# A change to a kernel

A Trainium2 kernel in raw Bass. Each change is traced through the code before it is run; then its result is given, and at the end why.

## The inputs

From the reference program:

~~~python
D_MODEL = 1024
BATCH = 1
SEQ = 256
DEPTH = 1
GDN_HEADS = 8
GDN_DK = 128
GDN_DV = 128
GDN_CONV = 4
GDN_CHUNK = 64
MLA_HEADS = 8
MLA_Q_RANK = 384
MLA_KV_RANK = 256
MLA_NOPE = 128
MLA_ROPE = 64
MLA_V = 128
ROPE_THETA = 10000.0
Q_BLOCK = 128
D_FF = 2816
FFN_CONV = 3
EPS = 1e-6
SPLIT_SIZES = (
    3 * GDN_HEADS * GDN_DK if GDN_DK == GDN_DV else 2 * GDN_HEADS * GDN_DK + GDN_HEADS * GDN_DV,
    GDN_HEADS * GDN_DV,
    GDN_HEADS,
    GDN_HEADS,
    MLA_Q_RANK,
    MLA_KV_RANK,
    MLA_ROPE,
    D_MODEL,
    D_MODEL,
)
D_IN = sum(SPLIT_SIZES)
SSD_EXPAND = 2
SSD_D_INNER = SSD_EXPAND * D_MODEL
SSD_HEAD_DIM = 64
SSD_N_HEADS = SSD_D_INNER // SSD_HEAD_DIM
SSD_N_GROUPS = 4
SSD_D_STATE = 128
SSD_CONV = 4
SSD_CHUNK = 128
SSD_CONV_DIM = SSD_D_INNER + 2 * SSD_N_GROUPS * SSD_D_STATE
ATT_HEAD_DIM = 64
ATT_N_HEADS = D_MODEL // ATT_HEAD_DIM
ATT_N_KV = 4
ATT_WINDOW = 128
ATT_BLOCK = 128
ATT_SCALE = ATT_HEAD_DIM ** -0.5
ROPE_THETA_2 = 500000.0
def setup_inputs(seed=0):
    out = dict(first_inputs(seed))
    for name, value in second_inputs(seed + 1).items():
        if name != "x":
            out[name + "_2"] = value
    return out
def setup_inputs(seed=0):
    import zlib
    import numpy as np
    out = dict(_drawn_inputs(seed))
    spreads = {}
    factors = {'mla_q_norm_g': 5.277,
     'mla_kv_norm_g': 2.962,
     'conv_b_2': 3.19,
     'ssd_norm_g_2': 3.843,
     'q_norm_g_2': 7.802,
     'k_norm_g_2': 8.0,
     'sinks_2': 52.976,
     'norm2_g_2': 2.867,
     'b_router_group_2': 7.979,
     'b_router_expert_2': 5.308}
    for name, (base, spread) in spreads.items():
        noise = np.random.default_rng([zlib.crc32(name.encode()), seed]).standard_normal(out[name].shape)
        drawn = base * np.exp(spread * noise) if base else spread * noise
        out[name] = __import__('jax').numpy.asarray(drawn.astype(out[name].dtype))
    for name, factor in factors.items():
        out[name] = (out[name] * factor).astype(out[name].dtype)
    return out
~~~

## The kernel

This version passes the check below. Parts that the changes do not touch are left out, as marked.

~~~python
from contextlib import ExitStack
import numpy as np
import concourse.bass as bass
from concourse import mybir
F32 = mybir.dt.float32
I32 = mybir.dt.int32
U32 = mybir.dt.uint32
ALU = mybir.AluOpType
ACT = mybir.ActivationFunctionType
AX = mybir.AxisListType
P = 128
SEQ = 256
TT = SEQ // P
D = 1024
KD = D // P
# ... lines 16 to 19 left out
LEVELS = 7
# ... lines 21 to 23 left out
D_FF = 2816
KF = D_FF // P
# ... lines 26 to 39 left out
assert GROUPS >= 2 * SEQ // CAP
RING = 6
SLOT = 2048
COLS = dict(norm_mix=8, conv_qkv=96, gdn_norm=1, mla_q=3, mla_kv=2, norm_ffn=8, conv_ffn=132,
# ... lines 44 to 51 stand in the diff
        out[name] = (at, n)
        at += n
    return out, at
# ... lines 55 to 60 stand in the diff
         + [("w_o_gdn", i, 2048) for i in range(4)] + [("w_o_mla", i, 2048) for i in range(4)]
         + [("w_out", i, 2048) for i in range(4)]
         + [("w_up", i, 2048) for i in range(22)] + [("w_down", i, 1408) for i in range(16)]
         + [("w_xbc2", i, 2048) for i in range(12)] + [("w_z2", i, 2048) for i in range(8)]
         + [("w_att2", i, 2048) for i in range(6)] + [("w_gates2", i, 2048) for i in range(8)]
         + [("w_ssd_out2", i, 2048) for i in range(8)] + [("w_attn_out2", i, 2048) for i in range(4)]
         + [("w_out2", i, 2048) for i in range(4)])
# ... lines 68 to 73 left out
def build(nc, A, out):
    ctx = ExitStack()
    with ctx:
        sems = {}
        def S(name):
            if name not in sems:
                sems[name] = ctx.enter_context(nc.semaphore(name))
            return sems[name]
# ... lines 82 to 85 left out
        col_sb, row_sb, con_sb = sb("col_sb", [P, NCOL]), sb("row_sb", [P, NROW]), sb("con_sb", [P, NCON])
        w_ab, w_dt, w_rt = sb("w_ab", [P, KD, 16]), sb("w_dt", [P, KD, 32]), sb("w_rt", [P, KD, 72])
        pos_sb = sb("pos_sb", [P, TT], I32)
        xT, hT = sb("xT", [P, KD, SEQ]), sb("hT", [P, KD, SEQ])
        def col(name, i=0, n=1):
            at = COL_AT[name][0] + i
            return col_sb[:, at:at + n]
# ... lines 93 to 98 left out
        ident, upto, before, ones = con("ident"), con("upto"), con("before"), con("ones")
        levels = con("level").rearrange("p (s i) -> p s i", s=LEVELS)
        eps = con("eps")
# ... lines 102 to 112 left out
        sq = sb("sq", [P, 2048])
        qkvT = area(0, 24, SEQ)
        ffT = area(0, KF, SEQ)
        mergedT = area(2048, KD, SEQ)
# ... lines 117 to 148 left out
        merged2T = area(6144, KD, SEQ)
# ... lines 150 to 166 left out
        cv, rs, tmp = (scratch[:, 1024 * n:1024 * n + 1024].rearrange("p (a b) -> p a b", a=2) for n in range(3))
# ... lines 168 to 196 left out
        def bank_free(*key):
            return free_sem[number(*key) % 8]
        def used(*key):
            return number(*key) // 8 + 1
        def counter():
            seen = {}
            def nth(name, more=1):
                seen[name] = seen.get(name, 0) + more
                return seen[name]
            return nth
        mask_at = CON_AT["level"][0]
        expert_slots = ([wide[:, n, :] for n in range(2, 8)] + [con_sb[:, mask_at:mask_at + SLOT]]
                        + [ring[(len(UNITS) + n) % RING][:, :] for n in range(RING)] + [wide[:, n, :] for n in range(2)])
        SLOTS = len(expert_slots)
        over_slots = [hT[:, :, :].rearrange("p k t -> p (k t)"), sq[:, :], scratch[:, 0:SLOT]]
# ... lines 212 to 224 left out
        def _(pe):
# ... lines 226 to 233 left out
                unit_product.append(None)
                pe.wait_ge(landed[u % RING], 16 * (u // RING + 1))
                return ring[u % RING]
# ... lines 237 to 256 stand in the diff
                unit_read()
            def to_tokens(key, name, src):
                w = take_unit(name).rearrange("p (k n) -> p k n", k=KD)
                b = new(key)
                pe.wait_ge(bank_free(key), used(key) - 1)
                for t in range(TT):
                    for k in range(KD):
                        m = mm(b[:, t * 256:(t + 1) * 256], src[:, k, t * P:(t + 1) * P], w[:, k, :],
# ... lines 265 to 280 stand in the diff
                total = kt * units_per_tile
                for j in range(tiles):
                    for h in range(units_per_tile):
# ... lines 284 to 300 stand in the diff
            b = new("gcum")
            pe.wait_ge(bank_free("gcum"), used("gcum") - 1)
            mm(b[:, 0:PROB], upto, glog, start=True, stop=True).then_inc(product_ready, 1)
            for i in range(8):
# ... lines 305 to 307 left out
                mm(b[:, :], ones, sq[:, (i % 2) * 512:(i % 2 + 1) * 512], start=True, stop=True).then_inc(product_ready, 1)
            for c in range(TT):
                for hq in range(2):
                    b = new("vt", c * 2 + hq)
                    pe.wait_ge(bank_free("vt", c * 2 + hq), used("vt", c * 2 + hq) - 1)
                    for p in range(4):
                        m = nc.tensor.transpose(b[:, p * P:(p + 1) * P], qkvT[:, 16 + hq * 4 + p, c * P:(c + 1) * P],
                                                ident)
                    m.then_inc(product_ready, 1)
            gates = iter(range(12))
            def fill_gate():
                i = next(gates, None)
                if i is not None:
                    to_features(("gates", i), "w_gates", hT)
            pe.wait_ge(S("l2_normed"), nth("l2_normed", 8))
            for hq in range(2):
                b = new("kt", hq)
                pe.wait_ge(bank_free("kt", hq), used("kt", hq) - 1)
                for p in range(4):
                    m = nc.tensor.transpose(b[:, p * P:(p + 1) * P], qkvT[:, 8 + hq * 4 + p, 0:P], ident)
                m.then_inc(product_ready, 1)
            for q in range(4):
                c, h0 = q // 2, (q % 2) * 4
                cs = slice(c * P, (c + 1) * P)
# ... lines 332 to 389 left out
            for q in range(4):
                pe.wait_ge(bank_free("YT", LEVELS - 1, q), used("YT", LEVELS - 1, q))
# ... lines 392 to 399 left out
            for hq in range(2):
                pe.wait_ge(bank_free("kt", hq), used("kt", hq))
# ... lines 402 to 437 left out
            for hp in range(4):
# ... lines 439 to 441 left out
                mm(b[:, :], ones, sq[:, hp * 512:(hp + 1) * 512], start=True, stop=True).then_inc(product_ready, 1)
# ... lines 443 to 453 left out
            mm(b[:, 0:SEQ], con("swap"), latT[:, 5, :], start=True, stop=True).then_inc(product_ready, 1)
# ... lines 455 to 486 left out
            for g in range(2):
# ... lines 488 to 490 left out
                mm(b[:, :], con("swap"), cv[:, g, :], start=True, stop=True).then_inc(product_ready, 1)
# ... lines 492 to 541 left out
            def fill_o_gdn(h):
                if h % 2 == 0:
                    to_features(("o_gdn", h // 2), "w_o_gdn", oaT)
            attention("mla", HEADS, mla_parts, lambda h, t: v_tok[:, t, h * P:(h + 1) * P], sc1, PT1, fill_o_gdn)
            for h in range(HEADS):
# ... lines 547 to 569 stand in the diff
            def fill2():
                key = next(fills, None)
                if key is not None:
                    to_tokens(key, "w_att2", hT)
# ... lines 574 to 576 left out
            mm(b[:, 0:64], upto, dA, start=True, stop=True).then_inc(product_ready, 1)
            for i in range(12):
                pe.wait_ge(bank_free("xbc", i), used("xbc", i))
            for c in range(TT):
                for j in range(4):
                    b = new("xt", c, j)
                    pe.wait_ge(bank_free("xt", c, j), used("xt", c, j) - 1)
                    for p in range(4):
                        m = nc.tensor.transpose(b[:, p * P:(p + 1) * P], xbcT[:, j * 4 + p, c * P:(c + 1) * P], ident)
# ... lines 586 to 588 left out
            for g in range(SSD_GROUPS):
                m = nc.tensor.transpose(b[:, g * P:(g + 1) * P], xbcT[:, 16 + g, 0:P], ident)
# ... lines 591 to 649 left out
            for j in range(4):
                b = new("qt2", j)
                pe.wait_ge(bank_free("qt2", j), used("qt2", j) - 1)
                for p in range(4):
                    tile, t = j * 2 + p // 2, p % 2
                    m = nc.tensor.transpose(b[:, p * P:(p + 1) * P], qkv_tok[:, t, tile * P:(tile + 1) * P], ident)
                m.then_inc(product_ready, 1)
            for j in range(2):
                b = new("kt2", j)
                pe.wait_ge(bank_free("kt2", j), used("kt2", j) - 1)
                for p in range(4):
                    kv, t = j * 2 + p // 2, p % 2
                    m = nc.tensor.transpose(b[:, p * P:(p + 1) * P], kdup[:, t, kv, :], ident)
# ... lines 663 to 670 left out
            def fill_gates2(h):
                if h % 3 == 1 and h < 15:
                    to_features(("gates2", 3 + h // 3), "w_gates2", hT)
# ... lines 674 to 677 left out
                pe.wait_ge(bank_free("ynt", n), used("ynt", n))
            for i in range(4):
                split_features(("o_ssd", i), "w_ssd_out2", ysT, 16, 1)
            for h in range(A_HEADS):
# ... lines 682 to 693 stand in the diff
                    pe.wait_ge(bank_free("h2t", t * 2 + j), used("h2t", t * 2 + j) - 1)
                    for p in range(4):
                        m = nc.tensor.transpose(b[:, p * P:(p + 1) * P], hT[:, j * 4 + p, t * P:(t + 1) * P], ident)
# ... lines 697 to 701 left out
            mm(b[:, 0:64], ones, oh[:, 0, :], start=True, stop=False)
            mm(b[:, 0:64], ones, oh[:, 1, :], start=False, stop=True)
            mm(b[:, 64:128], before, oh[:, 0, :], start=True, stop=True)
            mm(b[:, 128:192], ones, oh[:, 0, :], start=True, stop=False)
            m = mm(b[:, 128:192], before, oh[:, 1, :], start=False, stop=True)
# ... lines 707 to 710 left out
            mm(b[0:1, 0:P], rtx[:, 512:513], ident, start=True, stop=True).then_inc(product_ready, 1)
            for key, c0 in (("d_row", 384), ("g_row", 388)):
                b = new(key)
                pe.wait_ge(bank_free(key), used(key) - 1)
                for k in range(2):
                    for t in range(TT):
                        m = mm(b[:, k * SEQ + t * P:k * SEQ + (t + 1) * P],
                               rt[:, t, c0 + k:c0 + k + 1].to_broadcast([P, P]), ident, start=True, stop=True)
# ... lines 719 to 747 left out
            def turn(r, n):
# ... lines 749 to 751 left out
                nc.tensor.transpose(b[:, 0:P], hid[:, n, :], ident).then_inc(product_ready, 1)
# ... lines 753 to 810 left out
                out_of_hidden(r, 1)
            for n in range(4):
                scatter(GROUPS - 1, n)
# ... lines 814 to 829 stand in the diff
            def overflow(k, r):
                number_of = sp.value_load(be_row[0:1, r:r + 1], min_val=0, max_val=EXPERTS)
                expert_of = sp.value_load(be_row[0:1, P + r:P + r + 1], min_val=0, max_val=EXPERTS - 1)
                sp.dma_start(over_slots[k], A[KINDS[k]][bass.ds(expert_of, 1), :, :].rearrange("a p n -> (a p) n"),
                             cond=(number_of < EXPERTS)).then_inc(over_landed[k], 16)
            ring0 = 7
            for u, (name, r, e) in enumerate(EXPERT_UNITS):
                if u == 0:
                    sp.wait_ge(product_ready, made("o_swa", 0))
                elif ring0 <= u < ring0 + RING:
                    sp.wait_ge(product_ready, unit_product[U0 - RING + u - ring0] + 1)
                elif u == ring0 + RING:
                    sp.wait_ge(S("merged"), 8)
                elif u >= SLOTS:
                    if u == SLOTS:
                        sp.wait_ge(bank_free("be"), used("be"))
# ... lines 846 to 848 left out
                    sp.wait_ge(product_ready, made(READER[before_name], before_r, 1))
                    if u % OWN == (SLOTS + OWN - 1) % OWN:
                        overflow(KINDS.index(before_name), before_r + 1)
                sp.dma_start(expert_slots[u % SLOTS], A[name][e]).then_inc(expert_landed[u % SLOTS], 16)
            for u in range(len(EXPERT_UNITS), SLOTS + 3 * OWN * (GROUPS - 1), OWN):
                before_name, before_r, _ = EXPERT_UNITS[u - SLOTS]
                sp.wait_ge(product_ready, made(READER[before_name], before_r, 1))
                overflow(KINDS.index(before_name), before_r + 1)
            for n in range(4):
                sp.wait_ge(bank_free("scatter", GROUPS - 1, n), used("scatter", GROUPS - 1, n))
            sp.dma_start(out, xT[:, :, :]).then_inc(S("stored"), 16)
            sp.wait_ge(S("stored"), 16)
        @block.scalar
# ... lines 862 to 871 stand in the diff
                act.wait_ge(bank_free(key), used(key))
                A_(rs[:, 0, 0:SEQ], rs[:, 0, 0:SEQ], ACT.Exp, scale=-0.5).then_inc(S("rs_ready"), 1)
# ... lines 874 to 883 stand in the diff
            A_(sp_e, sp_t, ACT.Exp).then_inc(S("act_step"), 1)
            act.wait_ge(S("act_step"), nth("act_step"))
            A_(sp_e, sp_e, ACT.Ln, bias=ones[:, 0:1]).then_inc(S("sp_out"), 1)
            for i in range(3):
                act.wait_ge(product_ready, made("lat", i))
                A_(latT[:, 2 * i:2 * i + 2, :].rearrange("p k t -> p (k t)"), at("lat", i)[:, :],
                   ACT.Copy).then_inc(bank_free("lat", i), 1)
# ... lines 891 to 900 left out
            def l2_square(i):
                if i >= 2:
                    act.wait_ge(product_ready, made("l2", i - 2))
                A_(sq[:, (i % 2) * 512:(i % 2 + 1) * 512],
                   qkvT[:, 2 * i:2 * i + 2, :].rearrange("p k t -> p (k t)"), ACT.Square)\
# ... lines 906 to 909 left out
            for i in range(8):
# ... lines 911 to 915 left out
                A_(rs[:, i % 2, :], at(("l2", i))[:, :], ACT.Ln, bias=eps).then_inc(bank_free("l2", i), 1)
                act.wait_ge(bank_free("l2", i), used("l2", i))
                A_(rs[:, i % 2, :], rs[:, i % 2, :], ACT.Exp, scale=-0.5).then_inc(S("l2_root"), 1)
# ... lines 919 to 961 left out
            for hp in range(4):
                act.wait_ge(product_ready, made("oa", hp))
                A_(sq[:, hp * 512:(hp + 1) * 512], at(("oa", hp))[:, :], ACT.Square).then_inc(S("oa_squares"), 1)
            for hp in range(4):
# ... lines 966 to 968 left out
                A_(rs[:, hp % 2, :], at(("oan", hp))[:, :], ACT.Ln, bias=eps, scale=1.0 / P).then_inc(bank_free("oan", hp), 1)
                act.wait_ge(bank_free("oan", hp), used("oan", hp))
                A_(rs[:, hp % 2, :], rs[:, hp % 2, :], ACT.Exp, scale=-0.5).then_inc(S("oa_root"), 1)
# ... lines 972 to 976 left out
            A_(rs[:, 0, SEQ:512], at("latn")[:, SEQ:512], ACT.Ln, bias=eps, scale=1.0 / KV_RANK).then_inc(bank_free("latn"), 1)
            act.wait_ge(bank_free("latn"), used("latn"))
            A_(rs[:, 0, :], rs[:, 0, :], ACT.Exp, scale=-0.5).then_inc(S("lat_root"), 1)
# ... lines 980 to 995 left out
            def attention(name, heads, out_of, sink, sc, PT, fill):
# ... lines 997 to 1010 left out
                def weighed(h):
                    key = (name + "_o", h)
                    act.wait_ge(product_ready, made(key))
                    dst, src = out_of(h, at(key))
                    A_(dst, src, ACT.Copy).then_inc(bank_free(key), 1)
                for h in range(2):
                    exps(h)
                for h in range(heads):
                    if h + 2 < heads:
                        exps(h + 2)
                    fill(h)
                    turned(h)
                    if h >= 1:
# ... lines 1024 to 1039 stand in the diff
            A_(dt_e, dt_t, ACT.Exp).then_inc(S("act_step"), 1)
            act.wait_ge(S("act_step"), nth("act_step"))
            A_(dt_e, dt_e, ACT.Ln, bias=ones[:, 0:1]).then_inc(S("dt_out"), 1)
            for i in range(12):
                act.wait_ge(S("conv"), nth("conv"))
                for j in range(2):
                    m = A_(xbcT[:, 2 * i + j, :], cv[:, i % 2, j * SEQ:(j + 1) * SEQ], ACT.Silu,
                           bias=col("conv_b", 2 * i + j))
                m.then_inc(bank_free("xbc", i), 1)
# ... lines 1049 to 1086 left out
            for n in range(8):
# ... lines 1088 to 1098 left out
                A_(sq[:, 0:512], cv[:, n % 2, :], ACT.Square, accum_out=ssq[:, n:n + 1]).then_inc(S("act_step"), 1)
                act.wait_ge(S("act_step"), nth("act_step"))
                A_(ssq[:, n:n + 1], ssq[:, n:n + 1], ACT.Ln, bias=eps, scale=1.0 / 512).then_inc(S("act_step"), 1)
# ... lines 1102 to 1105 left out
            A_(qk_sq[:, :, :], qkv_tok[:, :, 0:QK_HEADS * A_DIM], ACT.Square).then_inc(S("qk_squares"), 1)
            act.wait_ge(S("qk_sums"), nth("qk_sums"))
            A_(qk_r, qk_ss, ACT.Ln, bias=eps, scale=1.0 / A_DIM).then_inc(S("act_step"), 1)
# ... lines 1109 to 1132 left out
            attention("swa", A_HEADS, swa_out, True, sc2, PT2, fill_gates2)
            for i in range(8):
                act.wait_ge(bank_free("gates2", i), used("gates2", i))
            for g in (gA, gB):
# ... lines 1137 to 1143 stand in the diff
                m = A_(rt[:, t, 72:80], rt[:, t, 0:8], ACT.Exp, bias=rt[:, t, 400:401], accum_out=rt[:, t, 401:402])
            m.then_inc(S("group_exp"), 1)
            for n in range(4):
                act.wait_ge(product_ready, made("h2t", n))
# ... lines 1148 to 1179 left out
        def _(dve):
            nth = counter()
            v = nc.vector
            def stt(dst, a, scalar, b, op0=ALU.mult, op1=ALU.mult):
                return v.scalar_tensor_tensor(out=dst, in0=a, scalar=scalar, in1=b, op0=op0, op1=op1)
            def tt(dst, a, b, op):
                return v.tensor_tensor(dst, a, b, op)
            def mul(dst, a, b):
                return v.tensor_tensor(dst, a, b, ALU.mult)
            def add(dst, a, b):
                return v.tensor_tensor(dst, a, b, ALU.add)
            def ts(dst, a, s1, s2=None, op0=ALU.mult, op1=None):
# ... lines 1192 to 1202 stand in the diff
                    for j in range(2):
                        w = col(name, (2 * i + j) * taps + taps - 1 - s_)
                        z = at(key)[:, j * SEQ:(j + 1) * SEQ - s_]
                        o = cv[:, i % 2, j * SEQ + s_:(j + 1) * SEQ]
                        m = ts(o, z, w) if s_ == 0 else stt(o, z, w, o, ALU.mult, ALU.add)
                    if s_ < taps - 1:
# ... lines 1209 to 1218 stand in the diff
            v3 = lambda ap: ap.rearrange("p (t n) -> p t n", t=TT)
            add(v3(z), pab[:, :, 0:8], rep(row("dt_bias"), TT, 8))
            v.tensor_copy(v3(bb), pab[:, :, 8:16]).then_inc(bank_free("ab"), 1)
# ... lines 1222 to 1226 left out
            stt(sp_t, z, 0.0, sp_e, ALU.max, ALU.add).then_inc(S("dve_step"), 1)
            dve.wait_ge(S("dve_step"), nth("dve_step"))
            stt(v3(glog), v3(sp_t), -1.0, rep(expA, TT, 8))
# ... lines 1230 to 1232 left out
            dve.wait_ge(S("late_loads"), nth("late_loads", 48))
            v.tensor_copy(pos_f, pos_sb[:, :]).then_inc(S("dve_step"), 1)
            dve.wait_ge(S("dve_step"), nth("dve_step"))
            for t in range(TT):
                m = ts(ang[:, t * 8:(t + 1) * 8], con("inv_freq"), pos_f[:, t:t + 1])
# ... lines 1238 to 1249 left out
            stt(red[:, 0:16], rnd[:, 0:16], -c1, ang, ALU.mult, ALU.add)
            stt(red[:, 16:32], rnd[:, 16:32], -c1, ang, ALU.mult, ALU.add).then_inc(S("dve_step"), 1)
            dve.wait_ge(S("dve_step"), nth("dve_step"))
            stt(red, rnd, -c2, red, ALU.mult, ALU.add).then_inc(S("dve_step"), 1)
            dve.wait_ge(S("dve_step"), nth("dve_step"))
            stt(red, rnd, -c3, red, ALU.mult, ALU.add).then_inc(S("dve_step"), 1)
# ... lines 1256 to 1268 left out
            for i in range(8):
                dve.wait_ge(S("l2_root"), nth("l2_root"))
                pair = qkvT[:, 2 * i:2 * i + 2, :].rearrange("p k t -> p (k t)")
                stt(pair, pair, float(P) ** -0.5 if i < 4 else 1.0, rs[:, i % 2, :]).then_inc(S("l2_normed"), 1)
# ... lines 1273 to 1281 left out
            for q in range(4):
                dve.wait_ge(S("decays"), nth("decays"))
                dec = quads(decay1[:, q, :])
                if q < 2:
                    v.tensor_copy(kds[:, q * 4:q * 4 + 4], dec[:, :, P - 1]).then_inc(S("dve_step"), 1)
                    dve.wait_ge(S("dve_step"), nth("dve_step"))
                    dve.wait_ge(product_ready, made("kt", q))
                    mul(kd[:, q * 4:q * 4 + 4, :], quads(at(("kt", q))[:, :]),
                                         b3(kds[:, q * 4:q * 4 + 4], 4, P)).then_inc(bank_free("kt", q), 1)
# ... lines 1291 to 1309 left out
            for q in range(4):
# ... lines 1311 to 1314 left out
                tt(TTr[:, q * 4:q * 4 + 4, :], rep(ident, 4, P), quads(BT[:, q % 2, :]), ALU.subtract).then_inc(S("dve_step"), 1)
# ... lines 1316 to 1319 left out
            for s_ in range(1, LEVELS):
# ... lines 1321 to 1323 left out
                for q in range(4):
                    four = slice(q * 4, q * 4 + 4)
                    for key, dst in (("TY", T), ("YT", TTr)) if s_ < LEVELS - 1 else (("YT", TTr),):
# ... lines 1327 to 1330 left out
                        tt(dst[:, four, :], dst[:, four, :], quads(at(k)[:, :]), ALU.subtract).then_inc(bank_free(k), 1)
# ... lines 1332 to 1341 left out
            for hp in range(4):
                dve.wait_ge(S("oa_root"), nth("oa_root"))
                key, pair = ("oa", hp), oaT[:, 2 * hp:2 * hp + 2, :].rearrange("p k t -> p (k t)")
                stt(pair, at(key)[:, :], col("gdn_norm"), rs[:, hp % 2, :]).then_inc(bank_free(key), 1)
# ... lines 1346 to 1356 left out
            mul(tmp[:, 0, 0:SEQ], at("krot")[:, 0:SEQ], con("rope_sin")).then_inc(bank_free("krot"), 1)
# ... lines 1358 to 1360 left out
            for g in range(2):
                key = ("qrot", g)
                dve.wait_ge(product_ready, made(key))
                pair = qpeT[:, 2 * g:2 * g + 2, :]
                mul(pair, quads(cv[:, g, :], 2), rep(con("rope_cos"), 2, SEQ))
                mul(quads(tmp[:, g, :], 2), quads(at(key)[:, :], 2), rep(con("rope_sin"), 2, SEQ)).then_inc(bank_free(key), 1)
# ... lines 1367 to 1369 left out
            def attention(name, heads, scale, mask, sink, sc, fill):
                def maxima(h):
# ... lines 1372 to 1376 left out
                    stt(s_, at(key)[:, 0:384], scale, con(mask), ALU.mult, ALU.add).then_inc(bank_free(key), 1)
# ... lines 1378 to 1403 left out
            def gated(first, i, merged):
                pair = slice(2 * i, 2 * i + 2)
                dve.wait_ge(product_ready, made(first, i))
                mul(merged[:, pair, :], quads(at((first, i))[:, :], 2), gA[:, pair, :]).then_inc(bank_free(first, i), 1)
            def merge(second, out_, merged):
                for i in range(4):
                    pair = slice(2 * i, 2 * i + 2)
                    dve.wait_ge(product_ready, made(second, i))
                    if i >= 2:
                        dve.wait_ge(S("merged"), nth("merged"))
                    mul(quads(tmp[:, i % 2, :], 2), quads(at((second, i))[:, :], 2),
                                                gB[:, pair, :]).then_inc(bank_free(second, i), 1)
                    dve.wait_ge(bank_free(second, i), used(second, i))
                    add(merged[:, pair, :], merged[:, pair, :], quads(tmp[:, i % 2, :], 2)).then_inc(S("merged"), 1)
                dve.wait_ge(S("merged"), nth("merged", 2))
                residual(out_)
            def residual(name):
                for i in range(4):
                    pair = slice(2 * i, 2 * i + 2)
                    dve.wait_ge(product_ready, made(name, i))
                    add(xT[:, pair, :], xT[:, pair, :], quads(at((name, i))[:, :], 2)).then_inc(bank_free(name, i), 1)
            def fill_o_gdn(h):
                if h % 2 == 0:
# ... lines 1427 to 1433 stand in the diff
            for i in range(KF):
                if i >= 2:
                    dve.wait_ge(S("ff"), nth("ff"))
                conv(("up1", i), i, 3, "conv_ffn")
                if i >= 1:
# ... lines 1439 to 1446 stand in the diff
            dve.wait_ge(bank_free("dt"), used("dt"))
            ts(dt_t, dt_, -1.0).then_inc(S("dve_step"), 1)
            dve.wait_ge(S("dve_step"), nth("dve_step"))
            tt(dt_t, dt_t, dt_, ALU.min).then_inc(S("dt_in"), 1)
            dve.wait_ge(S("dt_out"), nth("dt_out"))
            stt(dt_, dt_, 0.0, dt_e, ALU.max, ALU.add).then_inc(S("dve_step"), 1)
            dve.wait_ge(S("dve_step"), nth("dve_step"))
            stt(v32(dA), v32(dt_), -1.0, rep(expA2, TT, 32)).then_inc(S("dA"), 1)
            for i in range(12):
                if i >= 2:
                    dve.wait_ge(bank_free("xbc", i - 2), used("xbc", i - 2))
                conv(("xbc", i), i, 4, "conv2")
            dve.wait_ge(bank_free("xbc", 10), used("xbc", 10))
            dve.wait_ge(bank_free("xbc", 11), used("xbc", 11))
# ... lines 1461 to 1466 left out
            def mask_rows(n):
# ... lines 1468 to 1470 left out
                add(quads(decay2[:, n % 4, :]), quads(at(("arow", n))[:, :]), rep(con("neg_late"), 4, P))\
# ... lines 1472 to 1483 left out
            def y_turned(n):
                c, g = n // 4, n % 4
                dve.wait_ge(product_ready, made("ynt", n))
                mul(ysT[:, g * 4:g * 4 + 4, c * P:(c + 1) * P], quads(at(("ynt", n))[:, :]),
                                      b3(col("ssd_norm", g * 4, 4), 4, P)).then_inc(bank_free("ynt", n), 1)
            mask_rows(0)
            mask_rows(1)
            for n in range(8):
                c, g = n // 4, n % 4
                part = slice(g * 512, (g + 1) * 512)
# ... lines 1494 to 1514 left out
                mul(by_head(y), by_head(xs_tok[:, c, part]), b3(row("d_skip")[:, g * 8:g * 8 + 8], 8, 64)).then_inc(S("dve_step"), 1)
# ... lines 1516 to 1526 left out
                mul(y, y, zs[:, c, part]).then_inc(S("yz"), 1)
# ... lines 1528 to 1542 left out
            for t in range(TT):
                for h0, h1, gain in ((0, A_HEADS, "q_gain"), (A_HEADS, QK_HEADS, "k_gain")):
                    w = heads_of(t, h0, h1)
                    m = mul(w, w, rep(row(gain), h1 - h0, A_DIM))
# ... lines 1547 to 1570 left out
            m.then_inc(S("q_tok2"), 1)
            attention("swa", A_HEADS, ATT_SCALE, "swa_mask", True, sc2, lambda h: None)
            dve.wait_ge(S("gates2"), 2)
# ... lines 1574 to 1580 stand in the diff
            dve.wait_ge(bank_free("route"), used("route"))
            both = range(TT)
            for t in both:
# ... lines 1584 to 1597 left out
            for t in both:
                m = ts(rt[:, t, 88:96], con("iota")[:, 0:8], rt[:, t, 112:113], op0=ALU.is_equal)
# ... lines 1600 to 1670 left out
            for n in range(2, SEQ // CAP):
                stt(nblk, cnt, float(n * CAP), nblk, ALU.is_gt, ALU.add).then_inc(S("dve_step"), 1)
                dve.wait_ge(S("dve_step"), nth("dve_step"))
            v.tensor_tensor_scan(incl, ones[:, 0:64], nblk, 0.0, ALU.mult, ALU.add).then_inc(S("dve_step"), 1)
# ... lines 1675 to 1677 left out
            stt(over_add, start, float(P), con("own_base"), ALU.mult, ALU.subtract).then_inc(S("dve_step"), 1)
# ... lines 1679 to 1685 left out
            add(dest, rank, rep(con("own_base"), TT, EXPERTS)).then_inc(bank_free("counts"), 1)
# ... lines 1687 to 1692 left out
            stt(dest, block_, float(OWN * CAP), dest, ALU.mult, ALU.add).then_inc(S("dve_step"), 1)
# ... lines 1694 to 1705 left out
            ts(rtx[:, 384:448], incl, con("part")[:, 0:1], op0=ALU.is_le).then_inc(S("dve_step"), 1)
# ... lines 1707 to 1709 left out
            v.tensor_copy(be_row[:, 0:P], at("be")[0:1, 0:P])
            ts(be_row[:, P:2 * P], at("be")[0:1, 0:P], float(EXPERTS - 1), op0=ALU.min).then_inc(bank_free("be"), 1)
            for key, dst in (("d_row", d_row), ("g_row", g_row)):
                dve.wait_ge(product_ready, made(key))
                v.tensor_copy(dst[:, :, :].rearrange("p k t -> p (k t)"), at(key)[:, :]).then_inc(bank_free(key), 1)
            slot_of = rtx[:, 560:561]
            v.tensor_copy(slot_of, con("part")[:, 0:1]).then_inc(S("dve_step"), 1)
# ... lines 1717 to 1735 left out
            def scattered(r, n):
                key, part = ("scatter", r, n), slice(2 * n, 2 * n + 2)
                dve.wait_ge(product_ready, made(*key))
                add(xT[:, part, :], xT[:, part, :], quads(at(*key)[:, :], 2)).then_inc(bank_free(*key), 1)
# ... lines 1740 to 1760 left out
def constants():
# ... lines 1762 to 1779 left out
    swap = np.zeros((P, P))
# ... lines 1781 to 1795 left out
def tiles(w, kt, n):
# ... lines 1797 to 1801 left out
def lay_out(inp):
# ... lines 1803 to 1812 left out
    cols = [by_part(one("norm_mix_g")), by_part(one("conv_qkv_w")), by_part(one("gdn_norm_g")),
# ... lines 1814 to 1817 left out
    rows = [one("gdn_a_log"), one("gdn_dt_bias"), one("dt_bias_2"), one("a_log_2"), one("d_skip_2"),
# ... lines 1819 to 1823 left out
    a["w_lat"] = tiles(np.concatenate([wi[4], wi[5], wi[6], wi[6]], 1), KD, 256)
# ... lines 1825 to 1833 left out
    a["w_up"] = tiles(one("w_up").reshape(D, 2 * KF, P)[:, order].reshape(D, -1), KD, 256)
# ... lines 1835 to 1847 left out
    for name, kt in (("w_gate_e", KD), ("w_up_e", KD), ("w_down_e", 2)):
# ... lines 1849 to 1851 left out
def kernel(**inputs):
# ... lines 1853 to 1856 left out
    A = {name: nc.dram_tensor(name + "_dram", a.shape, mybir.dt.from_np(a.dtype), kind="ExternalInput").ap()
# ... lines 1858 to 1863 left out
~~~

## The check

Each version is built for the chip and then run in the instruction-level simulator with its race detector on. The run must end, and the outputs must be finite and agree with the reference within bounds. A version can fail by a data race, a semaphore race, a deadlock, NaN or inf, wrong values, a read of memory that it has not written, or a refusal by the build. The simulator fills memory that was never written with NaN and refuses most reads of bytes that still belong to an earlier tile. The race detector takes semaphore waits and drains, with what follows from them, as order. Queue order serves between TensorE's matmuls and transposes, except in the row-tile case below; on another engine it does not order a compute instruction's write after an earlier compute instruction's read, whatever the distance. It also counts as data races, when nothing orders them, two engines on one PSUM bank and 32-partition quadrant, reads included; two matmuls from different row tiles of one tiling mode into one bank and quadrant; and two Pool instructions in which different Q7 cores both read or both write the same 16 partitions, the cores being counted from each operand's start partition. A wait on an engine's compute instruction covers its earlier compute instructions. Most reads of SBUF or PSUM bytes last written under another tensor's name are refused, padding included.

## Change 1, to the kernel above

~~~diff
--- before.py
+++ after.py
@@ -44,8 +44,8 @@
             norm_final=8, norm1=8, conv2=96, conv_b=24, ssd_norm=16, norm2=8)
 ROWS = dict(a_log=8, dt_bias=8, dt_bias2=32, a_log2=32, d_skip=32, q_gain=64, k_gain=64, sinks=16,
             b_router=72)
-CONSTS = dict(ident=128, upto=128, before=128, ones=128, neg_late=128, level=LEVELS * 128, rope_cos=256,
-              rope_sin=256, swap=128, mla_mask=384, swa_mask=384, iota=128, part=2, inv_freq=8, eps=1, own_base=64)
+CONSTS = dict(ones=128, eps=1, ident=128, upto=128, before=128, neg_late=128, level=LEVELS * 128, rope_cos=256,
+              rope_sin=256, swap=128, mla_mask=384, swa_mask=384, iota=128, part=2, inv_freq=8, own_base=64)
 def offsets(sizes):
     at, out = 0, {}
     for name, n in sizes.items():
@@ -55,6 +55,7 @@
 COL_AT, NCOL = offsets(COLS)
 ROW_AT, NROW = offsets(ROWS)
 CON_AT, NCON = offsets(CONSTS)
+NFIRST = CONSTS["ones"] + CONSTS["eps"]
 UNITS = ([("w_lat", i, 2048) for i in range(3)] + [("w_qkv", i, 2048) for i in range(12)]
          + [("w_gates", i, 2048) for i in range(12)]
          + [("w_uq", i, 1536) for i in range(3)] + [("w_ukv", i, 2048) for i in range(2)]
@@ -237,20 +238,30 @@
             def unit_read():
                 unit_product[-1] = len(product) - 1
             def norm_sum(key, kt=KD, src=sq):
-                pe.wait_ge(S("squares"), nth("squares"))
                 b = new(key)
                 if used(key) > 1:
                     pe.wait_ge(bank_free(key), used(key) - 1)
                 for k in range(kt):
+                    if k % 2 == 0:
+                        pe.wait_ge(S("squares"), nth("squares"))
                     m = mm(b[:, 0:SEQ], ones, src[:, k * SEQ:(k + 1) * SEQ], start=(k == 0), stop=(k == kt - 1))
                 m.then_inc(product_ready, 1)
-            def to_features(key, name, src, kt=KD):
+            def each_normed(k):
+                pe.wait_ge(S("normed"), nth("normed"))
+            def each_merged(k):
+                if k % 2 == 0:
+                    pe.wait_ge(S("merged"), nth("merged"))
+            def each_ff(k):
+                pe.wait_ge(S("ff"), nth("ff"))
+            def to_features(key, name, src, kt=KD, fresh=None):
                 w = take_unit(name)[:, 0:kt * 256].rearrange("p (k n) -> p k n", k=kt)
                 b = new(key)
                 if used(key) > 1:
                     pe.wait_ge(bank_free(key), used(key) - 1)
                 for j in range(2):
                     for k in range(kt):
+                        if fresh is not None and j == 0:
+                            fresh(k)
                         m = mm(b[:, j * SEQ:(j + 1) * SEQ], w[:, k, j * P:(j + 1) * P], src[:, k, :],
                                start=(k == 0), stop=(k == kt - 1))
                 m.then_inc(product_ready, 1)
@@ -265,16 +276,18 @@
                                start=(k == 0), stop=(k == KD - 1))
                 m.then_inc(product_ready, 1)
                 unit_read()
-            def small_tokens(key, w, n, src):
+            def small_tokens(key, w, n, src, fresh=None):
                 b = new(key)
                 if used(key) > 1:
                     pe.wait_ge(bank_free(key), used(key) - 1)
                 for t in range(TT):
                     for k in range(KD):
+                        if fresh is not None and t == 0:
+                            fresh(k)
                         m = mm(b[:, t * n:(t + 1) * n], src[:, k, t * P:(t + 1) * P], w[:, k, :],
                                start=(k == 0), stop=(k == KD - 1))
                 m.then_inc(product_ready, 1)
-            def split_features(key, name, src, kt, units_per_tile, tiles=2):
+            def split_features(key, name, src, kt, units_per_tile, tiles=2, fresh=None):
                 b = new(key)
                 pe.wait_ge(bank_free(key), used(key) - 1)
                 first = len(unit_product)
@@ -284,17 +297,19 @@
                         w = take_unit(name)[:, 0:kt * P].rearrange("p (k n) -> p k n", k=kt)
                         for k in range(kt):
                             kk = h * kt + k
+                            if fresh is not None and j == 0:
+                                fresh(kk)
                             m = mm(b[:, j * SEQ:(j + 1) * SEQ], w[:, k, :], src[:, kk, :],
                                    start=(kk == 0), stop=(kk == total - 1))
                 m.then_inc(product_ready, 1)
                 for u in range(first, len(unit_product)):
                     unit_product[u] = len(product) - 1
-            pe.wait_ge(S("loads"), nth("loads", 16 * 4))
+            pe.wait_ge(S("ones_landed"), 16)
             norm_sum("norm_mix")
-            pe.wait_ge(S("normed"), nth("normed"))
+            for i in range(3):
+                to_features(("lat", i), "w_lat", hT, fresh=each_normed if i == 0 else None)
+            pe.wait_ge(S("loads"), nth("loads", 48))
             small_tokens("ab", w_ab, 16, hT)
-            for i in range(3):
-                to_features(("lat", i), "w_lat", hT)
             for i in range(12):
                 to_features(("qkv", i), "w_qkv", hT)
             pe.wait_ge(S("glog"), nth("glog"))
@@ -547,23 +562,20 @@
                 pe.wait_ge(bank_free("mla_o", h), used("mla_o", h))
             for i in range(4):
                 to_features(("o_mla", i), "w_o_mla", obT)
-            pe.wait_ge(S("merged"), nth("merged", 4))
             for i in range(4):
-                to_features(("out1", i), "w_out", mergedT)
+                to_features(("out1", i), "w_out", mergedT, fresh=each_merged if i == 0 else None)
             norm_sum("norm_ffn")
-            pe.wait_ge(S("normed"), nth("normed"))
             for i in range(KF):
-                to_features(("up1", i), "w_up", hT)
-            pe.wait_ge(S("ff"), nth("ff", KF))
+                to_features(("up1", i), "w_up", hT, fresh=each_normed if i == 0 else None)
             for i in range(4):
-                split_features(("down1", i), "w_down", ffT, KF // 2, 2)
+                split_features(("down1", i), "w_down", ffT, KF // 2, 2, fresh=each_ff if i == 0 else None)
             norm_sum("norm_final")
             norm_sum("norm1")
-            pe.wait_ge(S("normed"), nth("normed"))
-            pe.wait_ge(S("late_loads"), nth("late_loads", 48))
-            small_tokens("dt", w_dt, 32, hT)
             for i in range(12):
-                to_features(("xbc", i), "w_xbc2", hT)
+                to_features(("xbc", i), "w_xbc2", hT, fresh=each_normed if i == 0 else None)
+                if i == 0:
+                    pe.wait_ge(S("late_loads"), nth("late_loads", 48))
+                    small_tokens("dt", w_dt, 32, hT)
             for i in range(8):
                 to_tokens(("z", i), "w_z2", hT)
             fills = iter([("att2", i) for i in range(6)])
@@ -682,12 +694,10 @@
                 pe.wait_ge(bank_free("swa_o", h), used("swa_o", h))
             for i in range(4):
                 to_features(("o_swa", i), "w_attn_out2", oswT)
-            pe.wait_ge(S("merged"), nth("merged", 4))
             for i in range(4):
-                to_features(("out2", i), "w_out2", merged2T)
+                to_features(("out2", i), "w_out2", merged2T, fresh=each_merged if i == 0 else None)
             norm_sum("norm2")
-            pe.wait_ge(S("normed"), nth("normed"))
-            small_tokens("route", w_rt, 72, hT)
+            small_tokens("route", w_rt, 72, hT, fresh=each_normed)
             for t in range(TT):
                 for j in range(2):
                     b = new("h2t", t * 2 + j)
@@ -814,16 +824,20 @@
         U0 = len(UNITS)
         @block.sync
         def _(sp):
-            sp.dma_start(xT[:, :, :], A["x"]).then_inc(S("x_landed"), 16)
-            sp.dma_start(con_sb[:, :], A["consts"]).then_inc(S("loads"), 16)
-            sp.dma_start(col_sb[:, :], A["cols"]).then_inc(S("loads"), 16)
-            sp.dma_start(row_sb[:, :], A["rows"]).then_inc(S("loads"), 16)
-            sp.dma_start(w_ab[:, :, :], A["w_ab"]).then_inc(S("loads"), 16)
+            for n in range(4):
+                pair = slice(2 * n, 2 * n + 2)
+                sp.dma_start(xT[:, pair, :], A["x"][:, pair, :]).then_inc(S(f"x_landed{n}"), 16)
+                if n == 0:
+                    sp.dma_start(con_sb[:, 0:NFIRST], A["consts"][:, 0:NFIRST]).then_inc(S("ones_landed"), 16)
+            sp.dma_start(col_sb[:, :], A["cols"]).then_inc(S("cols_landed"), 16)
             for u, (name, i, n) in enumerate(UNITS):
                 if u >= RING:
                     sp.wait_ge(product_ready, unit_product[u - RING] + 1)
                 sp.dma_start(ring[u % RING][:, 0:n], A[name][i]).then_inc(landed[u % RING], 16)
                 if u == 2:
+                    sp.dma_start(row_sb[:, :], A["rows"]).then_inc(S("loads"), 16)
+                    sp.dma_start(w_ab[:, :, :], A["w_ab"]).then_inc(S("loads"), 16)
+                    sp.dma_start(con_sb[:, NFIRST:NCON], A["consts"][:, NFIRST:NCON]).then_inc(S("loads"), 16)
                     sp.dma_start(w_dt[:, :, :], A["w_dt"]).then_inc(S("late_loads"), 16)
                     sp.dma_start(w_rt[:, :, :], A["w_rt"]).then_inc(S("late_loads"), 16)
                     sp.dma_start(pos_sb[:, :], A["pos"]).then_inc(S("late_loads"), 16)
@@ -862,10 +876,11 @@
         def _(act):
             nth = counter()
             A_ = nc.scalar.activation
-            def squares_of_x(*keys):
-                for key in keys:
-                    act.wait_ge(bank_free(key), used(key))
-                A_(sq[:, :], xT[:, :, :].rearrange("p k t -> p (k t)"), ACT.Square).then_inc(S("squares"), 1)
+            def squares_of_x(ready):
+                for i in range(4):
+                    ready(i)
+                    A_(sq[:, 512 * i:512 * i + 512], xT[:, 2 * i:2 * i + 2, :].rearrange("p k t -> p (k t)"), ACT.Square)\
+                        .then_inc(S("squares"), 1)
             def root(key):
                 act.wait_ge(product_ready, made(key))
                 A_(rs[:, 0, 0:SEQ], at(key)[:, 0:SEQ], ACT.Ln, bias=eps, scale=1.0 / D).then_inc(bank_free(key), 1)
@@ -874,10 +889,10 @@
             def log_and_exp():
                 nc.scalar.preload_act_table_set("natural_log_exp_and_others")
             log_and_exp()
-            act.wait_ge(S("x_landed"), nth("x_landed", 16))
-            squares_of_x()
-            act.wait_ge(S("loads"), nth("loads", 64))
+            squares_of_x(lambda i: act.wait_ge(S(f"x_landed{i}"), 16))
+            act.wait_ge(S("ones_landed"), 16)
             root("norm_mix")
+            act.wait_ge(S("loads"), nth("loads", 48))
             act.wait_ge(S("sp_in"), nth("sp_in"))
             A_(expA, row("a_log"), ACT.Exp)
             A_(ab[:, 16:32], ab[:, 16:32], ACT.Exp, scale=-1.0)
@@ -1024,16 +1039,15 @@
                         weighed(h - 1)
                 weighed(heads - 1)
             attention("mla", HEADS, lambda h, b: (obT[:, h, :], b[:, 0:SEQ]), False, sc1, PT1, lambda h: None)
-            squares_of_x(*[("out1", i) for i in range(4)])
+            squares_of_x(lambda i: act.wait_ge(bank_free("out1", i), used("out1", i)))
             root("norm_ffn")
             for i in range(KF):
                 act.wait_ge(S("conv"), nth("conv"))
                 A_(cv[:, i % 2, 0:SEQ], cv[:, i % 2, 0:SEQ], ACT.Silu).then_inc(bank_free("up1", i), 1)
             log_and_exp()
-            squares_of_x(*[("down1", i) for i in range(4)])
+            squares_of_x(lambda i: act.wait_ge(bank_free("down1", i), used("down1", i)))
             root("norm_final")
-            act.wait_ge(S("x_new"), nth("x_new"))
-            squares_of_x()
+            squares_of_x(lambda i: act.wait_ge(S("x_new"), nth("x_new", 2)))
             root("norm1")
             act.wait_ge(S("dt_in"), nth("dt_in"))
             A_(expA2, row("a_log2"), ACT.Exp)
@@ -1137,7 +1151,7 @@
                 A_(g[:, :, :].rearrange("p k t -> p (k t)"), g[:, :, :].rearrange("p k t -> p (k t)"), ACT.Sigmoid)\
                     .then_inc(S("gates2"), 1)
             log_and_exp()
-            squares_of_x(*[("out2", i) for i in range(4)])
+            squares_of_x(lambda i: act.wait_ge(bank_free("out2", i), used("out2", i)))
             root("norm2")
             act.wait_ge(S("group_max"), nth("group_max"))
             for t in range(TT):
@@ -1192,11 +1206,10 @@
                 if op1 is None:
                     return v.tensor_scalar(dst, a, s1, None, op0)
                 return v.tensor_scalar(dst, a, s1, s2, op0, op1)
-            def norm(gain, dst):
+            def norm(gain, dst, done):
                 dve.wait_ge(S("rs_ready"), nth("rs_ready"))
                 for k in range(KD):
-                    m = stt(dst[:, k, :], xT[:, k, :], col(gain, k), rs[:, 0, 0:SEQ])
-                return m
+                    stt(dst[:, k, :], xT[:, k, :], col(gain, k), rs[:, 0, 0:SEQ]).then_inc(S(done), 1)
             def conv(key, i, taps, name):
                 dve.wait_ge(product_ready, made(key))
                 for s_ in range(taps):
@@ -1209,10 +1222,11 @@
                         m.then_inc(S("dve_step"), 1)
                         dve.wait_ge(S("dve_step"), nth("dve_step"))
                 m.then_inc(S("conv"), 1)
-            dve.wait_ge(S("x_landed"), nth("x_landed", 16))
-            dve.wait_ge(S("loads"), nth("loads", 64))
-            m = norm("norm_mix", hT)
-            m.then_inc(S("normed"), 1)
+            for n in range(4):
+                dve.wait_ge(S(f"x_landed{n}"), 16)
+            dve.wait_ge(S("cols_landed"), 16)
+            norm("norm_mix", hT, "normed")
+            dve.wait_ge(S("loads"), nth("loads", 48))
             dve.wait_ge(product_ready, made("ab"))
             pab = at("ab")[:, 0:32].rearrange("p (t n) -> p t n", t=TT)
             z, bb = ab[:, 0:16], ab[:, 16:32]
@@ -1427,7 +1441,7 @@
                     gated("o_gdn", h // 2, mergedT)
             attention("mla", HEADS, MLA_SCALE, "mla_mask", False, sc1, fill_o_gdn)
             merge("o_mla", "out1", mergedT)
-            norm("norm_ffn", hT).then_inc(S("normed"), 1)
+            norm("norm_ffn", hT, "normed")
             def ffn_product(i):
                 dve.wait_ge(bank_free("up1", i), used("up1", i))
                 mul(ffT[:, i, :], cv[:, i % 2, 0:SEQ], cv[:, i % 2, SEQ:512]).then_inc(S("ff"), 1)
@@ -1439,8 +1453,8 @@
                     ffn_product(i - 1)
             ffn_product(KF - 1)
             residual("down1")
-            norm("norm_final", xT).then_inc(S("x_new"), 1)
-            norm("norm1", hT).then_inc(S("normed"), 1)
+            norm("norm_final", xT, "x_new")
+            norm("norm1", hT, "normed")
             dve.wait_ge(product_ready, made("dt"))
             v32 = lambda ap: ap.rearrange("p (t n) -> p t n", t=TT)
             add(v32(dt_), v32(at("dt")[:, 0:64]), rep(row("dt_bias2"), TT, 32)).then_inc(bank_free("dt"), 1)
@@ -1574,7 +1588,7 @@
             for i in range(4):
                 gated("o_ssd", i, merged2T)
             merge("o_swa", "out2", merged2T)
-            norm("norm2", hT).then_inc(S("normed"), 1)
+            norm("norm2", hT, "normed")
             dve.wait_ge(product_ready, made("route"))
             add(rt[:, :, 0:72], at("route")[:, 0:144].rearrange("p (t n) -> p t n", t=TT),
                                     rep(row("b_router"), TT, 72)).then_inc(bank_free("route"), 1)
~~~

### Trace

1. The hunks in order.
 - CONSTS: ones and eps move to the front.
 - NFIRST: 129.
 - PE helpers: norm_sum waits on squares per pair. to_features, small_tokens and split_features gain `fresh`, over normed, merged and ff.
 - PE start: waits ones_landed, runs lat 0..2, waits loads 48, then ab.
 - PE middle: out1, up1, down1 and xbc 0 take per-k waits; dt follows xbc 0.
 - PE late: out2 and route.
 - SP: x in four DMAs, consts in two, cols on its own semaphore, the rest after unit 2.
 - ACT: squares_of_x in four pieces with a wait each.
 - DVE: norm increments per k; new start waits; x_new counts 8.

2. Constants. ones is 0:128, eps 128:129, ident 129:257, upto 257:385, before 385:513, neg_late 513:641, level from 641. Does the first DMA hold what the first norm needs? `con_sb[:, 0:NFIRST]` is columns 0..128, so ones and eps. The second is 129:NCON, disjoint. Offsets are multiples of 4 bytes, the alignment the Trainium skill's SBUF page asks of fp32.

3. `con_sb[:, mask_at:mask_at + SLOT]` takes 2048 columns from level: 896+256+256+128+384 = 1920, plus 128 of swa_mask. Does the move put a live constant in there? The order after level is unchanged, and iota, part, inv_freq and own_base still lie behind it. eps lay behind before and is now in front. The slot overwrites the same names as before. How constants() packs its columns is left out; nothing printed shows a fixed order, while con() follows CON_AT.

4. Loads. Who orders each first read?
 - PE reads ones after ones_landed 16; w_ab, ident and upto come after loads 48.
 - ACT reads eps in root after ones_landed; a_log and ones come after loads.
 - DVE waits four x_landed semaphores and cols_landed before norm, then loads before dt_bias.
 - ACT reads `col("conv_b", ...)` without waiting on cols_landed itself. It follows `act.wait_ge(S("conv"), ...)`, an increment DVE makes after its cols_landed wait, so the order carries over.
 - loads gets three DMAs of 16 and every waiter asks for the full 48, so no partial count is trusted. Each x piece has its own semaphore, which suits the Trainium skill's DMA page, where only the full count means landed data.

5. squares. ACT gives 4 per norm. norm_sum waits at k = 0, 2, 4, 6, values 1..4 for norm_mix, 5..8 for norm_ffn, up to 20 after norm2. Piece i is sq columns 512i..512i+511, which are k = 2i and 2i+1. The counts match. Hidden users of norm_sum cannot be checked on the printed lines.

6. Early overwrite of sq? In norm_ffn, piece 0 now waits only for bank_free of out1 0. The earlier sq readers include the matmuls of oan, and `made(...)` of later products is behind DVE's residual; those reads are complete. For norm1, ACT has already passed root("norm_final"), which waited for the norm_sum product. For norm_final, norm_ffn's product was waited for in the same way. Closed.

7. xT. residual adds pair i, then increments out1 i; ACT's piece i reads exactly that pair, while DVE is on pair i+1. norm_final writes xT[k] in place with x_new per k; ACT waits 2, 4, 6, 8, and piece 3 reads k = 6, 7 after 8. Before root("norm1") rewrites rs[:, 0], ACT has x_new 8, so DVE's reads of rs are over. DVE's norm1 reads its own xT writes only after rs_ready, which follows ACT's x_new 8. Can DVE overwrite xT under ACT's squares? rs_ready follows all squares through the PE product, so no.

8. normed. DVE gives 8 per hT norm. Takers: lat 0 (1..8), up1 0 (9..16), xbc 0 (17..24), route at t == 0 (25..32). norm_final increments x_new, not normed. Each taker waits only in its first pass, j == 0 or t == 0, and the second pass reads tiles already covered. dt, after xbc 0, reads hT with all 8 known. DVE's later norm writes to hT wait for rs_ready, behind a norm product that PE issues after all its earlier hT readers. The Trainium skill's tensor page has matmuls complete in program order.

9. merged. merge gives one per pair; each_merged waits at k = 0, 2, 4, 6 for 1..4, then 5..8 for out2. k = 2i needs pair i, whose add carries increment i+1. SP's wait for 8 still means both merges ended. DVE's own waits in merge are untouched.

10. ff. split_features runs j 0, h 0..1, k 0..10, so kk = 0..21 and values 1..22, one per ffn_product. At kk = 11 the wait is 12, and ffT[11] carries increment 12. PE has issued every up1 product before this, so DVE never waits on something behind PE's ff wait. down1 0's bank last held up1 14, freed as DVE and ACT go on. No cycle.

11. Reordered products. Numbers now are norm_mix 0, lat 1..3, ab 4, qkv from 5. qkv 3 is number 8, bank 0, and waits for norm_mix freed by ACT's Ln. qkv 4 needs lat 0, copied by ACT after sp_out, which depends on DVE and ab, already issued as product 4. No cycle. DVE's ab read is in bank 4 while PE writes others. For xbc 0 then dt, DVE waits for dt first, then conv of xbc 0; xbc 0 holds its bank meanwhile, and PE reaches dt without needing it freed. late_loads 48 is still waited for before w_dt, and precedes route's w_rt.

12. Accumulation left open while PE waits: in norm_sum or down1 0, no other matmul enters the bank between, and the bank wait stands before the first start. The neighbouring keys read by DVE or ACT are in different banks. Flags of start at k 0 are unchanged.

13. SP start: the three loads and three late loads are issued at u == 2, before any product wait at u == 6. unit_product[0] is lat 0, which depends only on x, ones, cols and unit 0, all issued. Five more semaphores are small against the 256 on the core, of which some are reserved, though the total is not printed.

14. Weighing: no count is off and no access is left unordered on the printed lines. The riskiest new access is ACT's Square of an xT pair while DVE still updates later pairs, closed by `bank_free("out1", i)` and by x_new in twos. What remains is the unseen column packing in constants() and hidden waits on the altered semaphores. The forecast is a pass.

Verdict before the run: it passes the check (chance of passing: 86 in 100).

### Result

The version passed the check. It also gave the right result on a Trainium2 chip.

## Why change 1 passed

A near version failed with a semaphore race:

~~~text
SemaphoreRace: Activation (I-11286) waits for semaphore $161 x_landed >= 16, which can be met by SP (I-8578) (incremented it to 16) and also by SP (I-8582) (incremented it to 64): on hardware the wait may pass after either.
~~~

From that version to this one:

~~~diff
--- before.py
+++ after.py
@@ -305,5 +305,5 @@
                 for u in range(first, len(unit_product)):
                     unit_product[u] = len(product) - 1
-            pe.wait_ge(S("loads"), nth("loads", 16))
+            pe.wait_ge(S("ones_landed"), 16)
             norm_sum("norm_mix")
             for i in range(3):
@@ -827,7 +827,7 @@
             for n in range(4):
                 pair = slice(2 * n, 2 * n + 2)
-                sp.dma_start(xT[:, pair, :], A["x"][:, pair, :]).then_inc(S("x_landed"), 16)
+                sp.dma_start(xT[:, pair, :], A["x"][:, pair, :]).then_inc(S(f"x_landed{n}"), 16)
                 if n == 0:
-                    sp.dma_start(con_sb[:, 0:NFIRST], A["consts"][:, 0:NFIRST]).then_inc(S("loads"), 16)
+                    sp.dma_start(con_sb[:, 0:NFIRST], A["consts"][:, 0:NFIRST]).then_inc(S("ones_landed"), 16)
             sp.dma_start(col_sb[:, :], A["cols"]).then_inc(S("cols_landed"), 16)
             for u, (name, i, n) in enumerate(UNITS):
@@ -890,6 +890,6 @@
                 nc.scalar.preload_act_table_set("natural_log_exp_and_others")
             log_and_exp()
-            squares_of_x(lambda i: act.wait_ge(S("x_landed"), nth("x_landed", 16)))
-            act.wait_ge(S("loads"), nth("loads", 16))
+            squares_of_x(lambda i: act.wait_ge(S(f"x_landed{i}"), 16))
+            act.wait_ge(S("ones_landed"), 16)
             root("norm_mix")
             act.wait_ge(S("loads"), nth("loads", 48))
@@ -1223,8 +1223,9 @@
                         dve.wait_ge(S("dve_step"), nth("dve_step"))
                 m.then_inc(S("conv"), 1)
-            dve.wait_ge(S("x_landed"), nth("x_landed", 64))
+            for n in range(4):
+                dve.wait_ge(S(f"x_landed{n}"), 16)
             dve.wait_ge(S("cols_landed"), 16)
             norm("norm_mix", hT, "normed")
-            dve.wait_ge(S("loads"), nth("loads", 64))
+            dve.wait_ge(S("loads"), nth("loads", 48))
             dve.wait_ge(product_ready, made("ab"))
             pab = at("ab")[:, 0:32].rearrange("p (t n) -> p t n", t=TT)
~~~

The likeliest break was the split of the load of x. It became four DMAs that are in flight together, and ACT squares each pair as it lands. The Trainium skill's page on DMA says a DMA runs on up to 16 engines that finish independently. Two DMAs in flight on one semaphore can therefore fill a count before the earlier one has landed.

The near version counted all four on `S("x_landed")`, and ACT waited with `nth("x_landed", 16)`. The message says that `x_landed >= 16` can be met by I-8578, which took it to 16, and also by I-8582, which took it to 64. ACT's first Square could then read a pair not fully landed; no chip run of that version is shown.

This version increments `S(f"x_landed{n}")` once per pair, and ACT waits for `S(f"x_landed{i}")` at 16, the full count of one DMA. The first constants have `ones_landed` in the same way, so they no longer share `loads` with the later three; the message does not name `loads`. `loads` is waited for only at 48, the total of its three DMAs.

The stepwise waits on `squares`, `normed`, `merged`, `ff` and `x_new` may use intermediate counts, because one compute engine raises each of them in order. Both the check and the chip run passed.

The trace in hindsight. The forecast was right. Step 4 decided it: each piece of x has its own semaphore, and every waiter on `loads` asks for the full 48, which is exactly the difference from the near version. Steps 5, 8, 9 and 10 recount correctly: 20 `squares`, 32 `normed`, 8 `merged` and 22 `ff` increments match their waits. Step 11's product numbers also hold, with `qkv` 3 as number 8 in bank 0.

Step 3 rested on the unprinted body of `constants()`, and steps 5 and 14 left room for hidden uses; the correct result settles those doubts for this version. Step 6 leaned partly on left-out readers of `sq`.

To carry over. When one load is split into several DMAs in flight, check that each partial wait has its own semaphore, or that the waiter asks for the full total of all DMAs on it, save those ordered after the wait or after the DMAs it counted. Counting up in steps is sound for increments that one compute engine makes in order, but not for overlapping DMAs.
